# A change to a kernel

A Trainium2 kernel in Tile. Each change is traced through the code before it is run; then its result is given, and at the end why.

## The inputs

From the reference program:

~~~python
D_MODEL = 2048
BATCH = 1
SEQ = 256
DEPTH = 2
N_A = DEPTH // 2
N_B = DEPTH - N_A
POOL_WINDOWS = (2, 4, 8, 16)
N_POOL_GROUPS = len(POOL_WINDOWS)
POOL_GROUP_DIM = D_MODEL // N_POOL_GROUPS
QK_NOPE_DIM = 128
QK_ROPE_DIM = 64
V_HEAD_DIM = 128
N_HEADS = D_MODEL // V_HEAD_DIM
KV_LORA_RANK = D_MODEL // 4
Q_LORA_RANK = ((1536 * D_MODEL // 7168 + 127) // 128) * 128
Q_HEAD_DIM = QK_NOPE_DIM + QK_ROPE_DIM
SM_SCALE = Q_HEAD_DIM ** -0.5
ROPE_THETA = 10000.0
Q_BLOCK = 128
FFN_DIM = ((8 * D_MODEL // 3 + 255) // 256) * 256
N_MOD = 6
EPS = 1e-6
kernel_name = "yoco_pool_mla_adaln_trunk"
_drawn_inputs = setup_inputs
def setup_inputs(seed: int = 0) -> dict:
    key = jax.random.key(seed)
    ks = jax.random.split(key, 32)
    f32 = jnp.float32
    def nrm(k, shape, std):
        return jax.random.normal(k, shape, f32) * std
    def gain(k, shape):
        return 1.0 + 0.02 * jax.random.normal(k, shape, f32)
    D, F, H = D_MODEL, FFN_DIM, N_HEADS
    positions = (jax.random.randint(ks[2], (BATCH, 1), 0, 1024, dtype=jnp.int32)
                 + jnp.arange(SEQ, dtype=jnp.int32)[None, :])
    return {
        "x": nrm(ks[0], (BATCH, SEQ, D), 1.0),
        "c": nrm(ks[1], (BATCH, D), 1.0),
        "positions": positions,
        "mod_w": nrm(ks[3], (DEPTH, D, N_MOD * D), 0.5 * D ** -0.5),
        "mod_b": nrm(ks[4], (DEPTH, N_MOD * D), 0.02),
        "norm_mix": gain(ks[5], (DEPTH, D)),
        "norm_ffn": gain(ks[6], (DEPTH, D)),
        "pool_w": nrm(ks[7], (N_A, N_POOL_GROUPS, POOL_GROUP_DIM, POOL_GROUP_DIM), POOL_GROUP_DIM ** -0.5),
        "pool_scale": gain(ks[8], (N_A, D)),
        "kv_mod_w": nrm(ks[9], (D, 2 * D), 0.5 * D ** -0.5),
        "kv_mod_b": nrm(ks[10], (2 * D,), 0.02),
        "kv_in_norm": gain(ks[11], (D,)),
        "w_dkv": nrm(ks[12], (D, KV_LORA_RANK), D ** -0.5),
        "kv_norm": gain(ks[13], (KV_LORA_RANK,)),
        "w_uk": nrm(ks[14], (KV_LORA_RANK, H * QK_NOPE_DIM), KV_LORA_RANK ** -0.5),
        "w_uv": nrm(ks[15], (KV_LORA_RANK, H * V_HEAD_DIM), KV_LORA_RANK ** -0.5),
        "w_kr": nrm(ks[16], (D, QK_ROPE_DIM), D ** -0.5),
        "w_dq": nrm(ks[17], (N_B, D, Q_LORA_RANK), D ** -0.5),
        "q_norm": gain(ks[18], (N_B, Q_LORA_RANK)),
        "w_uq": nrm(ks[19], (N_B, Q_LORA_RANK, H * Q_HEAD_DIM), Q_LORA_RANK ** -0.5),
        "w_o": nrm(ks[20], (N_B, H * V_HEAD_DIM, D), (H * V_HEAD_DIM) ** -0.5),
        "ffn_gate": nrm(ks[21], (DEPTH, D, F), D ** -0.5),
        "ffn_up": nrm(ks[22], (DEPTH, D, F), D ** -0.5),
        "ffn_down": nrm(ks[23], (DEPTH, F, D), F ** -0.5),
        "final_norm": gain(ks[24], (D,)),
    }
def setup_inputs(seed=0):
    import zlib
    import numpy as np
    out = dict(_drawn_inputs(seed))
    spreads = {}
    factors = {'norm_mix': 8.0,
     'norm_ffn': 6.677,
     'pool_scale': 8.0,
     'kv_mod_b': 8.0,
     'kv_in_norm': 26.648,
     'kv_norm': 33.003,
     'q_norm': 26.88,
     'final_norm': 8.107}
    for name, (base, spread) in spreads.items():
        noise = np.random.default_rng([zlib.crc32(name.encode()), seed]).standard_normal(out[name].shape)
        drawn = base * np.exp(spread * noise) if base else spread * noise
        out[name] = __import__('jax').numpy.asarray(drawn.astype(out[name].dtype))
    for name, factor in factors.items():
        out[name] = (out[name] * factor).astype(out[name].dtype)
    return out
~~~

## The kernel

This version passes the check below. Parts that the changes do not touch are left out, as marked.

~~~python
from contextlib import ExitStack, nullcontext
import numpy as np
import concourse.bass as bass
import concourse.tile as tile
from concourse import mybir
from concourse._compat import with_exitstack
F32 = mybir.dt.float32
F32R = mybir.dt.float32r
I32 = mybir.dt.int32
BF16 = mybir.dt.bfloat16
AF = mybir.ActivationFunctionType
ALU = mybir.AluOpType
AX = mybir.AxisListType
P = 128
T = 256
NT = T // P
D = 2048
KD = D // P
CH = 512
ND = D // CH
F = 5632
NF = F // CH
# ... lines 23 to 26 left out
HALF = ROPE // 2
QH = NOPE + ROPE
LORA = 512
KL = LORA // P
KO = H * NOPE // CH
SCALE = QH ** -0.5
EPS = 1e-6
WINDOWS = (2, 4, 8, 16)
NEG = -1e30
MAGIC = 12582912.0
STRIP = 32
NSTRIP = P // STRIP
C_ID = 0
C_MASK = C_ID + P
C_SWAP = C_MASK + P
C_FREQ = C_SWAP + P
# ... lines 43 to 50 stand in the diff
BEGUN = 6
ASIDE = 5
FFN0_UNITS, MLA_UNITS, HEAD_UNITS, WO_UNITS, FFN1_UNITS = 95, 6, 16, 8, 60
LATE, MLA_LATE, WO_LATE = 3, 9, 3
FOLD_WAIT, GATE_WAIT = 2, 1
V_NM, V_NF, V_KVIN, V_KVN, V_QN, V_PS, V_END = 0, 32, 64, 80, 84, 88, 104
def shape_constants():
    con = np.zeros((P, C_END), np.float32)
    con[:, C_ID:C_ID + P] = np.eye(P, dtype=np.float32)
    q = np.arange(P)
    con[:, C_MASK:C_MASK + P] = np.where(q[None, :] <= q[:, None], 0.0, NEG)
    con[q, C_SWAP + (q ^ HALF)] = 1.0
    freq = (10000.0 ** (-np.arange(0, ROPE, 2, dtype=np.float64) / ROPE)).astype(np.float32)
    con[:, C_FREQ] = freq[q % HALF]
    con[:, C_FOLD:C_FOLD + P] = q[:, None] % 32 == q[None, :] % 32
# ... lines 66 to 72 stand in the diff
        lag = t[None, :] - t[:, None]
        cnt = np.minimum(t + 1, w).astype(np.float32)
        full = np.where((lag >= 0) & (lag < w), np.float32(1.0) / cnt[None, :], np.float32(0.0))
        full = (full - np.eye(T, dtype=np.float32)).astype(np.float32)
        band[:, g, :T] = full[:P]
        band[:, g, T:] = full[P:, P:]
    return con, band.reshape(P, -1)
@with_exitstack
def tile_trunk(ctx: ExitStack, tc: tile.TileContext, a: dict, out: bass.AP):
    nc = tc.nc
    sync, act, dve, pe, pool = nc.sync, nc.scalar, nc.vector, nc.tensor, nc.gpsimd
    const = ctx.enter_context(tc.tile_pool(name="const", bufs=1))
    work = ctx.enter_context(tc.tile_pool(name="work", bufs=1))
    psum = ctx.enter_context(tc.tile_pool(name="psum", bufs=8, space=bass.MemoryType.PSUM))
    dram = ctx.enter_context(tc.tile_pool(name="dram", bufs=1, space=bass.MemoryType.DRAM))
    n_names = [0]
    def nm(s):
        n_names[0] += 1
        return f"{s}_{n_names[0]}"
    def raw_t(shape, dt=F32):
        return work.tile(shape, dt, tag="raw", bufs=6, name=nm("raw"))
    def hl_t(shape, dt=F32R):
        return work.tile(shape, dt, tag="hl", bufs=6, name=nm("hl"))
    def act_t(shape, dt=F32R):
        return work.tile(shape, dt, tag="act", bufs=8, name=nm("act"))
    def t2k(shape, dt=F32):
        return work.tile(shape, dt, tag="t2k", bufs=7, name=nm("t2k"))
    def small(shape, dt=F32, bufs=4):
        return work.tile(shape, dt, tag="sm", bufs=bufs, name=nm("sm"))
    def gate_t(shape, dt=F32):
        return work.tile(shape, dt, tag="gate", bufs=1, name=nm("gate"))
    def ps_t():
        return psum.tile([P, CH], F32, tag="ps", name=nm("ps"))
    x = const.tile([P, NT, D], F32, name="x")
    xn = [act_t([P, D], F32) for _ in range(NT)]
    con = const.tile([P, C_END], F32, name="con")
    ident = con[:, C_ID:C_ID + P]
    mask = con[:, C_MASK:C_MASK + P]
    swap = con[:, C_SWAP:C_SWAP + P]
    fold = con[:, C_FOLD:C_FOLD + P]
    crow = t2k([KD, P])
    vrows = t2k([V_END, P])
    brows = t2k([5 * KD, P])
    def load_x(tok):
        sync.dma_start(xn[tok], a["x"][0, tok * P:(tok + 1) * P, :])
    def load_rows(first, name, pattern, **sizes):
        src = a[name].rearrange(pattern, q=P)
        sync.dma_start(vrows[first:first + src.shape[0]], src)
# ... lines 121 to 128 stand in the diff
    load_ahead()
    load_rows(V_NM, "norm_mix", "l (r q) -> (l r) q")
    load_ahead()
    load_rows(V_NF, "norm_ffn", "l (r q) -> (l r) q")
    load_rows(V_KVIN, "kv_in_norm", "(r q) -> r q")
    load_x(1)
    load_rows(V_KVN, "kv_norm", "(r q) -> r q")
    load_ahead()
    load_rows(V_QN, "q_norm", "l (r q) -> (l r) q")
    load_rows(V_PS, "pool_scale", "l (r q) -> (l r) q")
    load_ahead()
    sync.dma_start(brows, a["mod_b"][0, :5 * D].rearrange("(r q) -> r q", q=P))
    band = hl_t([P, len(WINDOWS), BAND_W], F32)
    sync.dma_start(band, a["band"].rearrange("p (g n) -> p g n", g=len(WINDOWS)))
    load_ahead()
    ones_r = const.tile([P, P], F32R, name="ones")
    ones = t2k([P, P])
    pool.memset(ones, 1.0)
    act.activation(ones_r, ones, AF.Copy)
    ones = ones_r.bitcast(F32)
    mhalf = const.tile([P, NT], F32, name="mhalf")
    pool.memset(mhalf, -0.5)
    front = work.tile([P, KD * (STRIP + 7) + STRIP], F32, tag="acc", bufs=2, name="front")
    s_strip = front[:, :KD * STRIP].rearrange("p (k m) -> p k m", m=STRIP)
    one_strip = front[:, KD * (STRIP + 7):]
# ... lines 154 to 160 left out
    s_col = const.tile([P, KD], F32, name="s_col")
    act.activation(s_col, cps[:, :KD], AF.Silu)
    dve.tensor_copy(s_strip[:, :, 0], s_col)
    vcol = const.tile([P, V_PS], F32, name="vcol")
    def vectors():
# ... lines 166 to 171 left out
        for i in range(5):
            dve.tensor_scalar(out=bcol[:, i], in0=bps[:, i * KD:(i + 1) * KD], scalar1=1.0 if i in (1, 4) else 0.0,
                              scalar2=None, op0=ALU.add)
    cols = const.tile([P, 10, KD], F32, name="cols")
    class Part:
        def __init__(self, w, b, done):
            self.w, self.b, self.done, self.kt = w, b, done, 0
        def unit(self):
            if self.kt == 0:
                self.acc = work.tile([P, D], F32, tag="acc", bufs=2, name=nm("acc"))
                pool.memset(self.acc, 0.0)
                sync.dma_start(self.acc[0:1, :], self.b)
            r = raw_t([P, D])
            sync.dma_start(r, self.w[self.kt * P:(self.kt + 1) * P, :])
            self.add(r)
            self.kt += 1
            if self.kt == KD:
                self.done(self.acc)
        def add(self, r):
            dve.scalar_tensor_tensor(out=self.acc, in0=r, scalar=s_col[:, self.kt:self.kt + 1],
# ... lines 192 to 205 stand in the diff
        def use(self, r):
            last = self.kt + self.rows == KD
# ... lines 208 to 221 stand in the diff
        def sum(self, weights, r, last):
            first = self.bank is None
# ... lines 224 to 240 stand in the diff
        def unit(self):
            pick = slice(self.col, self.col + CH)
            if self.kt == 0:
                self.acc = work.tile([P, 2, CH], F32, tag="acc", bufs=2, name=nm("acc"))
                pool.memset(self.acc, 0.0)
                sync.dma_start(self.acc[0:1], self.b.rearrange("o (i n) -> o i n", i=2)[:, :, pick])
            r = raw_t([P, 2, 2, CH])
            rows = self.w[self.kt * P:(self.kt + 2) * P, :].rearrange("(k p) (i n) -> p k i n", p=P, i=2)
            for k in range(2):
                sync.dma_start(r[:, k], rows[:, k, :, pick])
            for k in range(2):
# ... lines 252 to 257 stand in the diff
    def folded(acc, n, fin):
        tr = raw_t([P, n])
        dve.transpose(tr, acc)
        part = acc[:, :n // 32]
        dve.tensor_reduce(out=part, in_=tr.rearrange("p (b j) -> p b j", j=32), axis=AX.X, op=ALU.add)
        def finish():
            pt = ps_t()
            pe.matmul(pt[:, :n // 32], lhsT=fold, rhs=part, start=True, stop=True)
            v = pt[:, :n // 32].rearrange("p (k r) -> p k r", r=4)
            for r in range(4):
                rows = slice(32 * r, 32 * r + 32)
                fin(v[rows, :, r], rows)
        pending.append((FOLD_WAIT, finish))
    def to_cols_folded(fin):
        return lambda acc: folded(acc, D, fin)
    def shift_to(i):
        return to_cols_folded(lambda pt, rows: dve.tensor_copy(cols[rows, i, :], pt))
    def scale_to(i, g):
        return to_cols_folded(lambda pt, rows: dve.scalar_tensor_tensor(
            out=cols[rows, i, :], in0=pt, scalar=1.0, in1=vcol[rows, g:g + KD], op0=ALU.add, op1=ALU.mult))
    gates = {}
    def gate_to(name):
        def done(acc):
            hi, lo = gate_t([P, D], F32R), work.tile([P, D], F32R, tag="acc", bufs=2, name=nm("acc"))
            act.activation(hi, acc, AF.Copy)
            dve.tensor_tensor(out=lo, in0=acc, in1=hi.bitcast(F32), op=ALU.subtract)
            def finish():
                banks = [ps_t() for _ in range(ND)]
                for j in range(ND):
                    js = slice(j * CH, (j + 1) * CH)
                    pe.matmul(banks[j], lhsT=ones_r, rhs=hi[:, js], start=True, stop=False)
                    pe.matmul(banks[j], lhsT=ones_r, rhs=lo[:, js], start=False, stop=True)
                gates[name] = gate_t([P, D])
                for j in range(ND):
                    act.activation(gates[name][:, j * CH:(j + 1) * CH], banks[j], AF.Copy)
            pending.append((GATE_WAIT, finish))
        return done
    def mod_part(l, i, done):
        cs = slice(i * D, (i + 1) * D)
        return Part(a["mod_w"][l][:, cs], a["mod_b"][l:l + 1, cs], done)
    def kv_part(i, done):
        cs = slice(i * D, (i + 1) * D)
        return Part(a["kv_mod_w"][:, cs], a["kv_mod_b"][None, cs], done)
    C_SM0, C_AM0, C_SF0, C_AF0, C_SKV, C_AKV, C_SM1, C_AM1, C_SF1, C_AF1 = range(10)
    background = []
    def push(part, units=KD):
        background.extend([part] * units)
    def pump(n):
        for _ in range(min(n, len(background))):
            background.pop(0).unit()
    rate, credit, goal = [0.0], [0.0], [10 ** 6]
    held = [False]
    def hold():
        held[0] = True
    def release(left, units):
        held[0] = False
# ... lines 314 to 325 left out
    def flush(*ins):
        todo = [f for wait, f in pending if wait == 0 or not ins]
        pending[:] = [(wait - 1, f) for wait, f in pending if wait and ins]
# ... lines 329 to 333 left out
    def split(r, shape):
        tick()
        hi, lo = hl_t(shape), hl_t(shape)
        with tc.high_priority(offset=100):
            hi_ins = act.activation(hi, r, AF.Copy)
        with tc.high_priority(offset=100):
            lo_ins = dve.tensor_tensor(out=lo, in0=r, in1=hi.bitcast(F32), op=ALU.subtract)
        flush(hi_ins, lo_ins)
        return hi, lo
    early, w_load = {}, [None]
    def w_unit(src):
        if repr(src) in early:
            return early.pop(repr(src))
        shape = [P, KL, src.shape[1]]
        r = raw_t(shape)
        w_load[0] = sync.dma_start(r, src.rearrange("(k p) n -> p k n", p=P))
# ... lines 350 to 360 stand in the diff
        for u in range(len(tiles)):
            hi, lo = w_unit(src[u * CH:(u + 1) * CH, :])
            proj_unit(banks, tiles[u], hi, lo, u == 0, u == len(tiles) - 1)
        return banks
    ssq = [None]
    def stat_start():
        ssq[0] = work.tile([P, NT, ND], F32, tag="ssq", bufs=2, name=nm("ssq"))
    def stat_piece(tok, j, src=None):
        junk = work.tile([P, CH], BF16, tag="junk", bufs=1, name=nm("junk"))
        src = x[:, tok, :] if src is None else src
        act.activation(junk, src[:, j * CH:(j + 1) * CH], AF.Square, accum_out=ssq[0][:, tok, j:j + 1])
    def rsqrt_mean(dst, ss, n):
        v = small([P, NT])
        dve.tensor_scalar(out=v, in0=ss, scalar1=1.0 / n, scalar2=EPS, op0=ALU.mult, op1=ALU.add)
        pool.tensor_tensor(out=dst, in0=v, in1=mhalf, op=ALU.pow)
    def stat_finish():
        with tc.high_priority(offset=2000):
            ss = small([P, NT])
            dve.tensor_reduce(out=ss, in_=ssq[0], axis=AX.X, op=ALU.add)
            rstd = work.tile([P, NT], F32, tag="rstd", bufs=2, name=nm("rstd"))
            rsqrt_mean(rstd, ss, D)
        return rstd
    def scaled(rstd, j, pressing=False):
        pieces = []
        for tok in range(NT):
            xr = t2k([P, CH])
            piece, scale = x[:, tok, j * CH:(j + 1) * CH], rstd[:, tok:tok + 1]
# ... lines 388 to 394 left out
    def turned_pieces(pieces):
        pts = []
        for h2 in range(2):
            pt = ps_t().rearrange("p (k t) -> p k t", k=2)
# ... lines 399 to 405 left out
    def modulated(pts, j, c_scale, c_shift):
        flush()
        t_ = act_t([P, 2, KL, T])
        with urgent() if j == 0 else nullcontext():
            for k in range(KL):
                scale, bias = (cols[:, i, j * KL + k:j * KL + k + 1] for i in (c_scale, c_shift))
                full = t2k([P, T])
# ... lines 413 to 427 left out
    aside = {}
    def stream_aside(l):
        if l == 0:
            return
        aside[l] = dram.tile([P, NT, D], F32, name=nm("aside"))
        with tc.issue_after(w_load[0].ins):
            sync.dma_start(aside[l], x)
    class StreamEnd:
        def __init__(self, l, gate):
            self.gate = gate
            self.parts = [act_t([P, D], F32) for _ in range(NT)]
            for tok in range(NT):
                sync.dma_start(self.parts[tok], aside[l][:, tok])
            self.fn = None
            if l == DEPTH - 1:
                self.fn = act_t([P, D], F32)
                sync.dma_start(self.fn, a["final_norm"][None, :].to_broadcast([P, D]))
            for j in range(ND):
                js = slice(j * CH, (j + 1) * CH)
                for tok in range(NT):
                    part, piece = self.parts[tok][:, js], x[:, tok, js]
                    dve.tensor_tensor(out=piece, in0=piece, in1=gate[:, js], op=ALU.mult)
                    dve.tensor_tensor(out=part, in0=piece, in1=part, op=ALU.add)
        def piece(self, bank, tok, j):
            js = slice(j * CH, (j + 1) * CH)
            part, piece = self.parts[tok][:, js], x[:, tok, js]
            with urgent():
# ... lines 455 to 457 left out
                if self.fn:
                    dve.tensor_tensor(out=part, in0=piece, in1=self.fn[:, js], op=ALU.mult)
        def finish(self, tok):
            rstd = stat_finish_of(tok)
            for half in range(2):
                part = self.parts[tok][:, half * D // 2:(half + 1) * D // 2]
                if half == 0:
                    act.activation(part, part, AF.Copy, scale=rstd)
                else:
                    dve.tensor_scalar(out=part, in0=part, scalar1=rstd, scalar2=None, op0=ALU.mult)
                sync.dma_start(out[0, tok * P:(tok + 1) * P, half * D // 2:(half + 1) * D // 2], part)
    def add_gated(bank, g, tok, j):
        js = slice(j * CH, (j + 1) * CH)
        t_ = t2k([P, CH])
        with urgent():
            dve.tensor_tensor(out=t_, in0=bank, in1=g[:, js], op=ALU.mult)
            dve.tensor_tensor(out=x[:, tok, js], in0=x[:, tok, js], in1=t_, op=ALU.add)
            stat_piece(tok, j)
    GATE, UP = range(2)
    def ffn_weights(l):
# ... lines 478 to 484 stand in the diff
            hi, lo = w_unit(self.w[j * CH:(j + 1) * CH, :])
# ... lines 486 to 494 stand in the diff
                if j == 0:
                    act.activation(part, banks[tok], AF.Copy)
                else:
                    dve.tensor_tensor(out=part, in0=banks[tok], in1=part, op=ALU.add)
        def result(self):
            return [self.banks[tok] if self.held else self.part[:, tok, :] for tok in range(NT)]
    def begin(l, chunks, held):
        begun = {}
        for c in chunks:
            begun[c] = [Begun(w, c, c in held) for w in ffn_weights(l)[:2]]
            if c not in held:
                shape = [P, 2, NT, CH]
                both = gate_t(shape) if c == 1 else act_t(shape, F32)
                for i in range(2):
                    begun[c][i].part = both[:, i]
        return begun
    def ffn(l, hT, gate_name, begun, then):
        wd = ffn_weights(l)[2]
# ... lines 513 to 518 left out
        def transposed(c):
            m = act_t([P, 2, KL, T])
            for tok in range(NT):
                pt = ps_t()
# ... lines 523 to 529 left out
        def down(i):
            g = GROUPS[i]
            last = g[-1] == NF - 1
# ... lines 533 to 536 left out
            for j in range(ND):
                js = slice(j * CH, (j + 1) * CH)
                banks = [ps_t() for _ in range(NT)]
                if last and j == ND - 1:
                    hold()
                if last and j == ND - 1 and l == DEPTH - 1:
                    weights = [w_unit(wd[c * CH:(c + 1) * CH, js]) for c in g]
# ... lines 544 to 549 left out
                for c in g:
                    hi, lo = w_unit(wd[c * CH:(c + 1) * CH, js])
# ... lines 552 to 578 left out
    def rope_tables():
# ... lines 580 to 585 left out
        parts, rest = [], two_pi
# ... lines 587 to 592 left out
        for unit in (65536.0, 1.0):
# ... lines 594 to 597 left out
        angc = t2k([P, T])
        dve.tensor_scalar(out=angc, in0=ang, scalar1=float(np.pi / 2), scalar2=None, op0=ALU.add)
        dve.tensor_scalar(out=kk, in0=angc, scalar1=float(np.pi), scalar2=-two_pi, op0=ALU.is_gt, op1=ALU.mult)
        dve.tensor_tensor(out=angc, in0=angc, in1=kk, op=ALU.add)
        for t_ in (ang, angc):
            dve.tensor_scalar(out=t_, in0=t_, scalar1=3.1415925, scalar2=-3.1415925, op0=ALU.min, op1=ALU.max)
        act.activation(cos_t, angc, AF.Sin)
        act.activation(sin_t, ang, AF.Sin)
        dve.tensor_scalar(out=sin_t, in0=sin_t, scalar1=con[:, C_SIGN:C_SIGN + 1], scalar2=None, op0=ALU.mult)
    def rope_start(bank):
        t_ = t2k([P, 2, T])
        act.activation(t_[:, 0, :], bank, AF.Copy)
        return t_
    def rope_end(t_, dsts):
        pt = ps_t()
        pe.matmul(pt[:, :T], lhsT=swap, rhs=t_[:, 0, :], start=True, stop=True)
        dve.tensor_tensor(out=t_[:, 1, :], in0=pt[:, :T], in1=sin_t, op=ALU.mult)
        dve.tensor_tensor(out=t_[:, 0, :], in0=t_[:, 0, :], in1=cos_t, op=ALU.mult)
        for rows, dst in dsts:
            dve.tensor_tensor(out=dst, in0=t_[rows, 0, :], in1=t_[rows, 1, :], op=ALU.add)
# ... lines 618 to 639 stand in the diff
                todo = KD // 2 if j + 1 >= ND - late else 0
                for n, (c, which) in enumerate((c, w) for c in begun for w in (GATE, UP)):
                    if n == 2 * len(begun) - 1:
                        hT.append(hidden(j + 1, pieces))
                    begun[c][which].block(j, hT[j])
                    if n == 2 * len(begun) - 5:
                        pieces = ahead(j + 1)
                    if todo:
                        pump(1)
# ... lines 649 to 663 stand in the diff
    block = Strips(3, True, block_cols)
    pooled, flat, wp, norm = {}, {}, {}, {}
    def pool_half(g, h2):
        if h2 == 0:
            norm[g] = []
            for tok in range(NT):
                n_ = t2k([P, CH])
                dve.tensor_scalar(out=n_, in0=xn[tok][:, g * CH:(g + 1) * CH], scalar1=rstd[:, tok:tok + 1], scalar2=None,
                                  op0=ALU.mult)
                norm[g].append(n_)
            pt = ps_t()
            pe.matmul(pt[:, :T], lhsT=ones, rhs=band[:, g, :T], start=True, stop=False)
            pe.matmul(pt[:, P:T], lhsT=ones, rhs=band[:, g, T:], start=False, stop=True)
            dve.tensor_copy(flat_all[:, g, :], pt[:, :T])
        pt = ps_t().rearrange("p (k t) -> p k t", k=2)
        for i in range(2):
            for tok in range(NT):
                ks = slice(g * CH + (2 * h2 + i) * P, g * CH + (2 * h2 + i + 1) * P)
                pe.transpose(pt[:, i, tok * P:(tok + 1) * P], xn[tok][:, ks], ident)
        act.activation(xT[:, g * KL + 2 * h2:g * KL + 2 * h2 + 2, :], pt, AF.Copy)
        pt = ps_t().rearrange("p (k t) -> p k t", k=2)
# ... lines 685 to 688 left out
        act.activation(pool_all[g // 2][:, g % 2, 2 * h2:2 * h2 + 2, :], pt, AF.Copy)
    def load_pool_w(g):
        wp[g] = act_t([P, KL, CH], F32)
        sync.dma_start(wp[g], a["pool_w"][0, g].rearrange("(k p) n -> p k n", p=P))
    def pool_modulate(g):
        for k in range(KL):
            kt = g * KL + k
            sh = t2k([P, T])
            act.activation(sh, flat_all[:, g, :], AF.Copy, scale=cols[:, C_SM0, kt:kt + 1])
            d_ = pool_all[g // 2][:, g % 2, k, :]
            dve.scalar_tensor_tensor(out=d_, in0=d_, scalar=cols[:, C_AM0, kt:kt + 1], in1=sh, op0=ALU.mult, op1=ALU.add)
    mixed = {}
    ysum = [t_.rearrange("p (g k t) -> p g k t", g=2, k=KL) for t_ in xn]
    def pool_product(g, n):
        if n % 2 == 0:
            mixed[g] = ps_t().rearrange("p (n t) -> p n t", n=2)
        ns = slice(n * P, (n + 1) * P)
        for k in range(KL):
            pe.matmul(mixed[g][:, n % 2, :], lhsT=wp[g][:, k, ns], rhs=pool_all[g // 2][:, g % 2, k, :],
# ... lines 708 to 735 stand in the diff
    def turn_back(g):
        for tok in range(NT):
            pt = ps_t()
            for k in range(KL):
                pe.transpose(pt[:, k * P:(k + 1) * P], xT[:, g * KL + k, tok * P:(tok + 1) * P], ident)
            dve.tensor_copy(back[tok][:, g * CH:(g + 1) * CH], pt)
# ... lines 742 to 758 stand in the diff
            act.activation(t_[:, 0, k, :], full, AF.Copy)
            mod_ins[0] = dve.tensor_tensor(out=t_[:, 1, k, :], in0=full, in1=t_[:, 0, k, :].bitcast(F32),
                                           op=ALU.subtract)
        return t_
# ... lines 763 to 770 stand in the diff
        then(6 + i, pool_half, i // 2, i % 2)
    then(16, rope_tables)
    for g in range(ND):
# ... lines 774 to 786 stand in the diff
        back = [t_.rearrange("p g k t -> p (g k t)") for t_ in pool_all]
        stat_start()
        for tok in range(NT):
            for j in range(ND):
                stat_piece(tok, j, xn[tok])
# ... lines 792 to 806 stand in the diff
    push(kv_part(0, shift_to(C_SKV)))
    push(kv_part(1, scale_to(C_AKV, V_KVIN)))
    push(mod_part(1, 0, shift_to(C_SM1)))
    push(mod_part(1, 1, scale_to(C_AM1, V_NM + KD)))
    push(mod_part(1, 2, gate_to("mla")))
    for j in range(ND):
        push(sf_block(1, j, C_SF1, C_AF1), KD // 2)
    push(mod_part(1, 5, gate_to("ffn1")))
    n_ffn1, n_blocks, n_mix = KD, KD // 2, KD
    n_late = n_ffn1 + LATE * n_blocks
    n_all = n_ffn1 + ND * n_blocks + n_mix
    hT, begun = start_ffn(0, first, hidden_T, lambda j, parts: halves_T(j, parts), ND - 1)
    plan(n_all + MLA_LATE, FFN0_UNITS)
    def then_attention():
        w_early(a["w_dkv"][0:CH, :])
    rstd = ffn(0, hT, "ffn0", begun, then_attention)
# ... lines 823 to 825 left out
    with tc.issue_after(mod_ins[0].ins):
        release(n_all, MLA_UNITS)
        ckv = [ps_t() for _ in range(NT)]
        for j in range(ND):
# ... lines 830 to 834 left out
            hi, lo = w_unit(a["w_dkv"][j * CH:(j + 1) * CH, :])
# ... lines 836 to 854 left out
        for tok in range(NT):
# ... lines 856 to 859 left out
        t_ = act_t([P, 2, KL, T])
        nat = []
        for tok in range(NT):
# ... lines 863 to 865 left out
        for h2, pt in enumerate(turned_pieces(nat)):
# ... lines 867 to 875 left out
    def keys_values(g):
# ... lines 877 to 880 left out
        hi, lo = w_unit(a["w_uk"][:, gs])
        head_T(kT, KG, lambda h, k: hi[:, k, h * P:(h + 1) * P], lambda h, k: lo[:, k, h * P:(h + 1) * P], ckvT)
        vb = proj(a["w_uv"][:, gs], [ckvT])
        for tok in range(NT):
            act.activation(v[:, tok, :], vb[tok], AF.Copy)
        return kT, v
    def head_T(dst, n, wh, wl, t_):
        for h0 in range(0, n, 2):
            pt = ps_t().rearrange("p (h t) -> p h t", h=2)
# ... lines 890 to 915 left out
        hi, lo = w_unit(a["w_dq"][0][j * CH:(j + 1) * CH, :])
# ... lines 917 to 951 left out
        t_ = rope_start(qb[:, :T])
# ... lines 953 to 1011 left out
        hi, lo = w_unit(w_o[u * CH:(u + 1) * CH, 0:CH])
        proj_unit(ob, oT[u], hi, lo, u == 0, u == KO - 1)
    late = None
# ... lines 1015 to 1029 left out
        late = probs
# ... lines 1031 to 1041 left out
        for tok in range(NT):
            add_gated(ob[tok], gates["mla"], tok, j)
    rstd = stat_finish()
    hT, begun = start_ffn(1, modulated(turned_pieces(scaled(rstd, 0, True)), 0, C_AF1, C_SF1),
                          lambda j: scaled(rstd, j),
                          lambda j, pieces: modulated(turned_pieces(pieces), j, C_AF1, C_SF1), LATE)
# ... lines 1048 to 1056 left out
    con, band = shape_constants()
# ... lines 1058 to 1067 left out
~~~

## The check

Each version is built for the chip and then run in the instruction-level simulator with its race detector on. The run must end, and the outputs must be finite and agree with the reference within bounds. A version can fail by a data race, a semaphore race, a deadlock, NaN or inf, wrong values, a read of memory that it has not written, or a refusal by the build. The simulator fills memory that was never written with NaN and refuses most reads of bytes that still belong to an earlier tile. Tile gives a tile its slot at its first write; tiles of one tag take their slots in the order in which the code first writes them, while other ready work may be reordered; a deadlock over slots is found when the kernel is built. The race detector takes semaphore waits and drains, with what follows from them, as order. Queue order serves between TensorE's matmuls and transposes, except in the row-tile case below; on another engine it does not order a compute instruction's write after an earlier compute instruction's read, whatever the distance. It also counts as data races, when nothing orders them, two engines on one PSUM bank and 32-partition quadrant, reads included; two matmuls from different row tiles of one tiling mode into one bank and quadrant; and two Pool instructions in which different Q7 cores both read or both write the same 16 partitions, the cores being counted from each operand's start partition. A wait on an engine's compute instruction covers its earlier compute instructions. Most reads of SBUF or PSUM bytes last written under another tensor's name are refused, padding included.

## Change 1, to the kernel above

~~~diff
--- before.py
+++ after.py
@@ -43,8 +43,8 @@
 C_SIGN = C_FREQ + 1
 C_FOLD = C_SIGN + 1
 C_SEL = C_FOLD + P
-C_PAIR = C_SEL + NSTRIP
-C_END = C_PAIR + 2
+C_ALL = C_SEL + NSTRIP
+C_END = C_ALL + 1
 BAND_W = T + P
 FFN_STEPS = "p0 p1 t0 p2 t1 p3 t2 p4 p5 d0 t3 t4 p6 t5 d1 p7 t6 p8 t7 p9 t8 d2 p10 t9 t10 d3".split()
 GROUPS = ([0, 1, 2], [3, 4, 5], [6, 7, 8], [9, 10])
@@ -66,7 +66,7 @@
     con[:, C_SIGN] = np.where(q % ROPE < HALF, -1.0, 1.0)
     for i in range(NSTRIP):
         con[i * STRIP, C_SEL + i] = 1.0
-        con[i * STRIP, C_PAIR + i % 2] = 1.0
+        con[i * STRIP, C_ALL] = 1.0
     band = np.zeros((P, len(WINDOWS), BAND_W), np.float32)
     t = np.arange(T)
     for g, w in enumerate(WINDOWS):
@@ -121,8 +121,8 @@
     ahead = []
     def load_ahead():
         kt = len(ahead)
-        ahead.append(raw_t([P, 1, NSTRIP, CH]))
-        sync.dma_start(ahead[kt].rearrange("p k i n -> p (k i n)"), a["mod_w"][0, kt * P:(kt + 1) * P, :D])
+        ahead.append(raw_t([P, NSTRIP, CH]))
+        sync.dma_start(ahead[kt].rearrange("p i n -> p (i n)"), a["mod_w"][0, kt * P:(kt + 1) * P, :D])
     load_x(0)
     sync.dma_start(crow, a["c"].rearrange("b (r q) -> (b r) q", q=P))
     sync.dma_start(con, a["con"])
@@ -192,14 +192,16 @@
                                      in1=self.acc, op0=ALU.mult, op1=ALU.add)
     class Strips:
         def __init__(self, i, pair, done, aside=()):
-            self.aside, self.acc, self.bank = aside, None, None
-            self.n, self.rows, self.done, self.kt = (2, 2, done, 0) if pair else (NSTRIP, 1, done, 0)
-            w = a["mod_w"][0][:, i * D:(i + self.rows) * D]
-            self.w = w.rearrange("(k p) (i n) -> p k i n", p=P, i=2)[:, :, :, :CH] if pair else                 w.rearrange("(k p) (i n) -> p k i n", p=P, i=NSTRIP)
+            self.aside, self.acc, self.bank, self.done, self.kt = aside, None, None, done, 0
+            self.rows = NSTRIP if pair else 1
+            w = a["mod_w"][0][:, i * D:(i + 1 + pair) * D]
+            self.w = w.rearrange("(k p) (i n) -> p k i n", p=P, i=2)[:, :, :, :CH // 2] if pair else \
+                w.rearrange("(k p) (i n) -> p k i n", p=P, i=NSTRIP)
         def load(self):
-            r = raw_t([P, self.rows, self.n, CH])
+            r = raw_t([P, NSTRIP, CH])
             for k in range(self.rows):
-                sync.dma_start(r[:, k], self.w[:, self.kt + k])
+                dst = r[:, k].rearrange("p (i n) -> p i n", i=2) if self.rows > 1 else r
+                sync.dma_start(dst, self.w[:, self.kt + k])
             return r
         def unit(self):
             self.use(self.load())
@@ -208,14 +210,14 @@
             if self.kt in self.aside:
                 s_ = s_col[:, self.kt:self.kt + 1]
                 if self.acc is None:
-                    self.acc = work.tile([P, 1, NSTRIP, CH], F32, tag="acc", bufs=2, name=nm("acc"))
+                    self.acc = work.tile([P, NSTRIP, CH], F32, tag="acc", bufs=2, name=nm("acc"))
                     dve.tensor_scalar(out=self.acc, in0=r, scalar1=s_, scalar2=None, op0=ALU.mult)
                 else:
                     dve.scalar_tensor_tensor(out=self.acc, in0=r, scalar=s_, in1=self.acc, op0=ALU.mult, op1=ALU.add)
             else:
-                self.sum(lambda k: s_strip[:, self.kt + k, :], r, last and self.acc is None)
+                self.sum(lambda m: s_strip[:, self.kt + m % self.rows, :], r, last and self.acc is None)
             if last and self.acc is not None:
-                self.sum(lambda k: one_strip, self.acc, True)
+                self.sum(lambda m: one_strip, self.acc, True)
             self.kt += self.rows
             if self.kt == KD:
                 self.done(self.columns())
@@ -224,17 +226,15 @@
             if first:
                 self.bank = ps_t()
             for m in range(NSTRIP):
-                k, i = m // self.n, m % self.n
-                pe.matmul(self.bank[m * STRIP:(m + 1) * STRIP, :], lhsT=weights(k), rhs=r[:, k, i, :], start=first, stop=last)
+                pe.matmul(self.bank[m * STRIP:(m + 1) * STRIP, :], lhsT=weights(m), rhs=r[:, m], start=first, stop=last)
         def columns(self):
             rows = t2k([P, CH])
             act.activation(rows, self.bank, AF.Copy)
-            pick = con[:, C_SEL:C_SEL + NSTRIP] if self.rows == 1 else con[:, C_PAIR:C_PAIR + 2]
-            pt = ps_t()
+            pick = con[:, C_SEL:C_SEL + NSTRIP] if self.rows == 1 else con[:, C_ALL:C_ALL + 1]
+            n, pt = pick.shape[1], ps_t()
             for b in range(KL):
-                pe.matmul(pt[:, b * self.n:(b + 1) * self.n], lhsT=rows[:, b * P:(b + 1) * P], rhs=pick, start=True,
-                          stop=True)
-            return pt[:, :KL * self.n].rearrange("p (b i) -> p i b", i=self.n)
+                pe.matmul(pt[:, b * n:(b + 1) * n], lhsT=rows[:, b * P:(b + 1) * P], rhs=pick, start=True, stop=True)
+            return pt[:, :KL * n].rearrange("p (b i) -> p i b", i=n)
     class BlockPart:
         def __init__(self, w, b, col, done):
             self.w, self.b, self.col, self.done, self.kt = w, b, col, done, 0
@@ -252,6 +252,24 @@
                 dve.scalar_tensor_tensor(out=self.acc, in0=r[:, k], scalar=s_col[:, self.kt + k:self.kt + k + 1],
                                          in1=self.acc, op0=ALU.mult, op1=ALU.add)
             self.kt += 2
+            if self.kt == KD:
+                self.done(self.acc)
+    class HalfPart:
+        def __init__(self, w, b, col, done):
+            self.w = w.rearrange("(k p) (i n) -> p k i n", p=P, i=2)[:, :, :, col:col + CH // 2]
+            self.b, self.done, self.kt = b.rearrange("o (i n) -> o i n", i=2)[:, :, col:col + CH // 2], done, 0
+        def unit(self):
+            if self.kt == 0:
+                self.acc = work.tile([P, 2, CH // 2], F32, tag="acc", bufs=2, name=nm("acc"))
+                pool.memset(self.acc, 0.0)
+                sync.dma_start(self.acc[0:1], self.b)
+            r = raw_t([P, KL, 2, CH // 2])
+            for k in range(KL):
+                sync.dma_start(r[:, k], self.w[:, self.kt + k])
+            for k in range(KL):
+                dve.scalar_tensor_tensor(out=self.acc, in0=r[:, k], scalar=s_col[:, self.kt + k:self.kt + k + 1],
+                                         in1=self.acc, op0=ALU.mult, op1=ALU.add)
+            self.kt += KL
             if self.kt == KD:
                 self.done(self.acc)
     pending = []
@@ -350,11 +368,12 @@
         return split(r, shape)
     def w_early(src):
         early[repr(src)] = w_unit(src)
-    def proj_unit(banks, t_, hi, lo, first, last, toks=range(NT)):
+    def proj_unit(banks, t_, hi, lo, first, last, toks=range(NT), k0=0):
         for part in [[tok] for tok in toks] if last else [toks]:
-            order = [(w, i, k, tok) for w, i in ((hi, 0), (hi, 1), (lo, 0)) for k in range(KL) for tok in part]
+            order = [(w, i, k, tok) for w, i in ((hi, 0), (hi, 1), (lo, 0)) for k in range(hi.shape[1])
+                     for tok in part]
             for n, (w, i, k, tok) in enumerate(order):
-                pe.matmul(banks[tok], lhsT=t_[:, i, k, tok * P:(tok + 1) * P], rhs=w[:, k, :],
+                pe.matmul(banks[tok], lhsT=t_[:, i, k0 + k, tok * P:(tok + 1) * P], rhs=w[:, k, :],
                           start=first and n < len(part), stop=last and n >= len(order) - len(part))
     def proj(src, tiles):
         banks = [ps_t() for _ in range(NT)]
@@ -478,7 +497,7 @@
         return a["ffn_gate"][l], a["ffn_up"][l], a["ffn_down"][l]
     class Begun:
         def __init__(self, w, c, held):
-            self.w, self.c, self.held, self.part = w[:, c * CH:(c + 1) * CH], c, held, None
+            self.w, self.c, self.held, self.part, self.later = w[:, c * CH:(c + 1) * CH], c, held, None, 0
         def block(self, j, t_):
             if not self.held or j == 0:
                 self.banks = [ps_t() for _ in range(NT)]
@@ -486,9 +505,16 @@
             ends = not self.held
             proj_unit(self.banks, t_, hi, lo, ends or j == 0, ends or j == ND - 1)
             if not self.held:
-                pending.append((0, lambda banks=self.banks: self.gather(banks, j)))
+                pending.append((0, lambda banks=self.banks: self.gather(banks, j + self.later)))
                 if j == ND - 1:
                     flush()
+        def half(self, h, t_, hi, lo):
+            if not self.held or h == 0:
+                self.banks = [ps_t() for _ in range(NT)]
+            ends = not self.held
+            proj_unit(self.banks, t_, hi, lo, ends or h == 0, ends, k0=h * KL // 2)
+            if not self.held:
+                pending.append((0, lambda banks=self.banks: self.gather(banks, h)))
         def gather(self, banks, j):
             for tok in range(NT):
                 part = self.part[:, tok, :]
@@ -618,22 +644,26 @@
     xT = x.rearrange("p t d -> p (t d)").rearrange("p (k t) -> p k t", t=T)
     krT = const.tile([P, 2, T], F32, name="krT")
     rstd_b = krT[:, 0, :]
-    def sf_block(l, j, cshift, cscale):
-        g0 = V_NF + l * KD + j * KL
-        kt = slice(j * KL, (j + 1) * KL)
+    def sf_block(l, j, cshift, cscale, half=False):
+        kt = slice(j * KL + (KL // 2 if half else 0), (j + 1) * KL)
+        n = kt.stop - kt.start
         def fin(v, rows):
-            dve.tensor_copy(cols[rows, cshift, kt], v[:, :KL])
-            dve.scalar_tensor_tensor(out=cols[rows, cscale, kt], in0=v[:, KL:], scalar=1.0,
-                                     in1=vcol[rows, g0:g0 + KL], op0=ALU.add, op1=ALU.mult)
+            dve.tensor_copy(cols[rows, cshift, kt], v[:, :n])
+            dve.scalar_tensor_tensor(out=cols[rows, cscale, kt], in0=v[:, n:], scalar=1.0,
+                                     in1=vcol[rows, V_NF + l * KD + kt.start:V_NF + l * KD + kt.stop], op0=ALU.add,
+                                     op1=ALU.mult)
         def done(acc):
-            folded(acc.rearrange("p i n -> p (i n)"), 2 * CH, fin)
+            folded(acc.rearrange("p i n -> p (i n)"), 2 * n * P, fin)
         cs = slice(3 * D, 5 * D)
-        return BlockPart(a["mod_w"][l][:, cs], a["mod_b"][l:l + 1, cs], j * CH, done)
+        part = HalfPart if half else BlockPart
+        return part(a["mod_w"][l][:, cs], a["mod_b"][l:l + 1, cs], kt.start * P, done)
     def start_ffn(l, first, ahead, hidden, late):
         begun = begin(l, range(BEGUN), (0,))
         hT = [first]
         with tc.issue_after(mod_ins[0].ins):
-            for j in range(ND - 1):
+            if l == 0:
+                hT.append(first_halves(begun, first))
+            for j in range(l == 0, ND - 1):
                 if l == 0 and j == 1:
                     for tok in range(NT):
                         sync.dma_start(aside[0][:, tok], back[tok])
@@ -649,15 +679,42 @@
                         todo -= 1
                 pump(todo)
         return hT, begun
+    def half_unit(c, h):
+        shape = [P, 2, KL // 2, CH]
+        r = raw_t(shape)
+        for i, w in enumerate(ffn_weights(0)[:2]):
+            rows = w[h * CH // 2:(h + 1) * CH // 2, c * CH:(c + 1) * CH]
+            w_load[0] = sync.dma_start(r[:, i], rows.rearrange("(k p) n -> p k n", p=P))
+        return r, shape
+    FIRST_PUMPS = (2, 1, 1, 1, 1, 2), (2, 2, 0, 0, 0, 0)
+    def first_halves(begun, t_):
+        for h in range(2):
+            for c in begun:
+                if h == 1 and c == BEGUN - 1:
+                    after = halves_T(1, ahead)
+                hi, lo = first_unit if h + c == 0 else split(*half_unit(c, h))
+                if h == 0 and c == BEGUN - 1:
+                    halves_T(0, hidden_T(0, 1), 1, t_)
+                for i in range(2):
+                    begun[c][i].half(h, t_, hi[:, i], lo[:, i])
+                if h == 0 and c < 2:
+                    turn_back(2 + c)
+                if h == 1 and c == BEGUN - 3:
+                    ahead = hidden_T(1)
+                pump(FIRST_PUMPS[h][c])
+        for c in begun:
+            for b in begun[c]:
+                b.later = 1
+        return after
     def with_bias(dst, v, i, factor=None):
-        kt = slice(0, v.shape[1] * KL)
-        col = lambda t_: t_[:, kt].rearrange("p (i b) -> p i b", b=KL)
+        n = v.shape[1] * v.shape[2]
+        col = lambda t_: t_[:, :n].rearrange("p (i b) -> p i b", b=v.shape[2])
         dve.tensor_tensor(out=col(dst), in0=v, in1=col(bcol[:, i]), op=ALU.add)
         if factor is not None:
             dve.tensor_tensor(out=col(dst), in0=col(dst), in1=col(factor), op=ALU.mult)
     def block_cols(v):
-        with_bias(cols[:, C_SF0, :], v[:, 0:1], 3)
-        with_bias(cols[:, C_AF0, :], v[:, 1:2], 4, vcol[:, V_NF:V_NF + KD])
+        with_bias(cols[:, C_SF0, :], v[:, :, :2], 3)
+        with_bias(cols[:, C_AF0, :], v[:, :, 2:], 4, vcol[:, V_NF:V_NF + KD])
     shift = Strips(0, False, lambda v: with_bias(cols[:, C_SM0, :], v, 0))
     scale = Strips(1, False, lambda v: with_bias(cols[:, C_AM0, :], v, 1, vcol[:, V_NM:V_NM + KD]))
     gate = Strips(2, False, lambda v: with_bias(gm_col, v, 2, ps_col), range(0, KD - 2, 2))
@@ -708,28 +765,22 @@
                       start=k == 0, stop=k == KL - 1)
         if n % 2 == 1:
             act.activation(ysum[g // 2][:, g % 2, n - 1:n + 1, :], mixed[g], AF.Copy)
+    squares = {}
     def mix_in(g):
         for h2 in range(2):
             for k in range(2 * h2, 2 * h2 + 2):
                 kt = g * KL + k
                 dve.scalar_tensor_tensor(out=xT[:, kt, :], in0=ysum[g // 2][:, g % 2, k, :], scalar=gm_col[:, kt:kt + 1],
                                          in1=xT[:, kt, :], op0=ALU.mult, op1=ALU.add)
-            pair = xT[:, g * KL + 2 * h2:g * KL + 2 * h2 + 2, :]
-            if g + h2 == 0:
-                act.activation(squares, pair, AF.Square)
-            else:
-                sq = t2k([P, 2, T])
-                act.activation(sq, pair, AF.Square)
-                late.append(lambda sq=sq: dve.tensor_tensor(out=squares, in0=squares, in1=sq, op=ALU.add))
-                if len(late) > 1:
-                    late.pop(0)()
-    late = []
-    def norm_sums():
-        late.pop()()
-        for tok in range(NT):
-            for k in range(2):
-                pe.matmul(total[:, tok:tok + 1], lhsT=squares[:, k, tok * P:(tok + 1) * P], rhs=ones[:, 0:1],
-                          start=tok + k == 0, stop=tok + k == 2)
+            sq = t2k([P, 2, T])
+            act.activation(sq, xT[:, g * KL + 2 * h2:g * KL + 2 * h2 + 2, :], AF.Square)
+            squares[g, h2] = sq
+    def norm_sums(g):
+        for k in range(KL):
+            for tok in range(NT):
+                pe.matmul(total[:, tok:tok + 1], lhsT=squares[g, k // 2][:, k % 2, tok * P:(tok + 1) * P],
+                          rhs=ones[:, 0:1], start=g + k + tok == 0, stop=g == ND - 1 and k == KL - 1 and tok == NT - 1)
+    def norm_finish():
         rsqrt_mean(rstd_x1, total[:, :NT], D)
         for tok in range(NT):
             dve.tensor_scalar(out=diag[:, tok, :], in0=ident, scalar1=rstd_x1[:, tok:tok + 1], scalar2=None, op0=ALU.mult)
@@ -742,17 +793,18 @@
     def norm_spread():
         pe.matmul(total[:, T:], lhsT=ones, rhs=diag.rearrange("p t q -> p (t q)"), start=True, stop=True)
         act.activation(rstd_b, total[:, T:], AF.Copy)
-    def hidden_T(j):
+    def hidden_T(j, h=None):
         parts = []
-        for k in range(KL):
+        for k in range(KL) if h is None else range(h * 2, h * 2 + 2):
             if k % 2 == 0:
                 both = t2k([P, 2, T])
             dve.tensor_tensor(out=both[:, k % 2, :], in0=xT[:, j * KL + k, :], in1=rstd_b, op=ALU.mult)
             parts.append(both[:, k % 2, :])
         return parts
-    def halves_T(j, parts):
-        t_ = act_t([P, 2, KL, T])
-        for k, full in enumerate(parts):
+    def halves_T(j, parts, h=0, t_=None):
+        t_ = act_t([P, 2, KL, T]) if t_ is None else t_
+        for n, full in enumerate(parts):
+            k = n + h * 2
             kt = j * KL + k
             scale, bias = (cols[:, i, kt:kt + 1] for i in (C_AF0, C_SF0))
             act.activation(full, full, AF.Identity, scale=scale, bias=bias)
@@ -763,8 +815,7 @@
     after = {}
     def then(n, f, *args):
         after.setdefault(n, []).append((f, args))
-    first = []
-    units = [shift] * KD + [scale] * KD + [gate] * KD + [block] * (KD // 2)
+    units = [shift] * KD + [scale] * KD + [gate] * KD + [block] * (KD // NSTRIP)
     n_mix, n_block = 2 * KD, 3 * KD
     then(0, vectors)
     for i in range(2 * ND):
@@ -774,13 +825,9 @@
         then(n_mix - 8 + 2 * g, load_pool_w, g)
         then(n_mix - 1 + 3 * g - (g > 0), pool_modulate, g)
         for q in range(4):
-            then(n_mix + 1 + 4 * g + q, pool_product, g, q)
-        then(n_block - (g < ND - 1), mix_in, g)
-        then(n_block + 1 + g, turn_back, g)
-    then(n_block + 3, norm_sums)
-    then(n_block + 5, norm_spread)
-    then(n_block + 5, lambda: first.append(hidden_T(0)))
-    then(n_block + 4, lambda: w_early(ffn_weights(0)[GATE][0:CH, 0:CH]))
+            then(min(n_mix + 4 * g + q, n_block - 2), pool_product, g, q)
+        then(n_block - 1, mix_in, g)
+        then(n_block + g, norm_sums, g)
     with tc.manual_schedule():
         flat_all = hl_t([P, len(WINDOWS), T], F32)
         pool_all = [act_t([P, 2, KL, T], F32) for _ in range(2)]
@@ -792,15 +839,25 @@
         rstd = stat_finish()
         for n, part in enumerate(units):
             if n == n_block - 1:
-                squares, diag, total, rstd_x1 = t2k([P, 2, T]), t2k([P, NT, P]), ps_t(), small([P, NT])
+                diag, total, rstd_x1 = t2k([P, NT, P]), ps_t(), small([P, NT])
+            if n == n_block + 2:
+                r, shape = half_unit(0, 0)
             if n < len(ahead):
                 part.use(ahead[n])
             else:
                 part.unit()
             for f, args in after.get(n, ()):
                 f(*args)
-        first = halves_T(0, first[0])
+        norm_finish()
+        hi, lo = first_unit = hl_t(shape), hl_t(shape)
+        act.activation(hi, r, AF.Copy)
+        norm_spread()
+        first = halves_T(0, hidden_T(0, 0))
+        dve.tensor_tensor(out=lo, in0=r, in1=hi.bitcast(F32), op=ALU.subtract)
+        for g in range(2):
+            turn_back(g)
     aside[0] = dram.tile([P, NT, D], F32, name=nm("aside"))
+    push(sf_block(0, 0, C_SF0, C_AF0, True), KD // KL)
     for j in range(1, ND):
         push(sf_block(0, j, C_SF0, C_AF0), KD // 2)
     push(mod_part(0, 5, gate_to("ffn0")))
~~~

### Trace

1. Hunks in order.
- Constants: `C_PAIR` (2 columns) becomes `C_ALL` (1 column).
- `load_ahead` tiles become `[P, NSTRIP, CH]`.
- `Strips` in pair mode now takes 4 k rows of two 256-column pieces. `sum` and `columns` are reindexed.
- `HalfPart` is new and uses tags acc and raw.
- `proj_unit` gains `k0` and takes its k count from `hi.shape[1]`.
- `Begun` gains `half` and `later`.
- `sf_block` gains `half`.
- `start_ffn` calls `first_halves` for layer 0. `half_unit` and `FIRST_PUMPS` are new.
- `with_bias` and `block_cols` are resized.
- `mix_in` keeps its squares in t2k tiles. `norm_sums(g)` accumulates in `total`, and `norm_finish` is split off.
- `hidden_T` and `halves_T` take a half.
- The `then` table and the tail of the manual block change, and a half `sf_block(0, 0)` is pushed.

2. Strips in pair mode. `self.w` is `[P, 16, 2, 256]`. `r[:, k]` has 512 elements, viewed as (2, 256), so the DMA shapes agree. For m=0..3, `m % self.rows` is m, so strip m receives row block kt+m; trips run at kt=0, 4, 8 and 12, and `last` holds at 12. Strip m lands on partitions 32m. The `C_ALL` column has ones at 0, 32, 64 and 96, so the four strips sum. `pt[:, b:b+1]` for b=0,1 is shift and for b=2,3 is scale, which matches `v[:, :, :2]` and `v[:, :, 2:]`. With rows=1, m % 1 = 0 and the destination is the whole `r`, as before. `with_bias` uses n=2 for the block and n=16 for the others. Indices are right.

3. HalfPart. With `half`, kt is slice(2, 4), n=2 and the column is 256. The accumulator is 512 wide. `folded` gets 512, giving 16 block sums and v of `[P, 4, 4]`. `v[:, :2]` is shift and `v[:, 2:]` is scale, written to columns 2 and 3. Four units reach kt=16. The memset covers all of acc before the bias DMA to row 0. Nothing unwritten is read.

4. Are columns 2 and 3 of C_SF0/C_AF0 traced before `halves_T(0, hidden_T(0, 1), 1, t_)`? The pumps for h=0 are 2, 1, 1, so the four HalfPart units end after c=2 and the fold is pending with wait 2. The split at c=3 makes it 1, the split at c=4 makes it 0, and the split at c=5 runs it. The read stands just after that split. Closed, with no margin to spare.

5. The same for block 1. Pumps 1, 1, 2 and then 2, 2 give 8 units, done after h=1, c=1. The splits at c=2 and c=3 count down and c=4 runs the fold. `halves_T(1, ahead)` is at c=5. The read comes after it. `ahead` and `after` are locals, both assigned before use.

6. Accumulation in `Begun`. For held c=0: h=0 starts, h=1 continues, blocks 1 and 2 continue, and a later block with j=3 stops. For the others, gather 0 copies and gather 1 adds. `later` only matters for j=0, which layer 0 no longer calls. `range(True, 3)` gives 1 and 2. `t_` is read at k=0,1 after those are written, and at k=2,3 in h=1 after they are written.

7. PSUM banks in `first_halves`. Held chunk 0 has 4 banks and chunk 1 takes 4 more, with gathers still pending. `turn_back(3)` asks for a ninth. The gathers are traced at the c=2 split and do not depend on `turn_back`. This stretch is outside the manual block, so ready ACT and DVE work may be placed first. The fold before the c=4 gathers has the same form. Both waits can be satisfied. Act slots: two pool_all, first, four partials and `after` make 8 of 8, and the aside DMAs free two before the next.

8. `total` bits. `start` is true only at g=k=tok=0. It clears the bank's bits, so column 1's first matmul finds its bit clear and overwrites, as the Trainium skill's page "PSUM — Partial Sum Buffer" states for two groups in one bank. Later matmuls add. `norm_spread` starts afresh at columns 256..511 after DVE has read columns 0 and 1. Sums are correct.

9. Pool order. Products of g=3 fall at 44, 45, 46, 46. `pool_modulate` is at 31, 34, 37, 40, ahead of products at 32, 36, 40, 44; at 40 the modulate of g=3 does not touch the product of g=2. All `mix_in` calls fall at 47, after the gate's `done`. Data order holds.

10. t2k slots for the squares. `sq = t2k([P, 2, T])` is written twice per `mix_in`, and all four `mix_in` calls are at `n_block - 1` = 47. That makes eight tiles. Their only readers are `norm_sums(g)` at 48, 49, 50 and 51. The tag has `bufs=7`. Even with every other t2k tile free, squares[0,0] to squares[3,0] fill seven slots. The write of squares[3,1] needs squares[0,0] released, and its last reader is in `norm_sums(0)`, one unit later. The removed code kept one `squares` tile and at most two pending `sq` tiles, so it never reached this.

11. Can a reorder resolve step 10? On the queues alone it could. ACT would wait, while PE could run unit 48 and `norm_sums(0)`, neither of which needs squares[3,1]. But the code is inside `with tc.manual_schedule():`, whose name says that the written order is kept. In that order the eighth first write meets seven slots whose releases all lie behind instructions not yet placed. The printed lines do not show whether manual order is global or per engine. If global, the build finds a slot deadlock.

12. The tail. `half_unit(0, 0)` at 50 holds one raw tile among six. `first_unit` takes two hl slots after band and flat_all are done. `columns()` at 51 needs one t2k slot, freed by `norm_sums(0)` to `norm_sums(2)`. `diag` is written after that. These fit.

13. Weighing. Indices, pump counts, accumulation flags and bank use all close. The one break is eight live squares against seven t2k slots, in a block of fixed order. The forecast is a deadlock over slots at build. If manual order binds only each engine's own queue, the version would pass.

Verdict before the run: it deadlocks (chance of passing: 42 in 100).

### Result

The version passed the check. It also gave the right result on a Trainium2 chip.

## Why change 1 passed

A near version read memory that it had not written, or went out of bounds:

~~~text
RuntimeError: Attempt to read data for sbuf tensor cols_112 (id: 25) accessed memory that's uninitialized
~~~

From that version to this one:

~~~diff
--- before.py
+++ after.py
@@ -687,13 +687,13 @@
             w_load[0] = sync.dma_start(r[:, i], rows.rearrange("(k p) n -> p k n", p=P))
         return r, shape
-    FIRST_PUMPS = (1, 1, 1, 1, 1, 2), (2, 2, 1, 0, 0, 0)
+    FIRST_PUMPS = (2, 1, 1, 1, 1, 2), (2, 2, 0, 0, 0, 0)
     def first_halves(begun, t_):
         for h in range(2):
             for c in begun:
-                if h == 0 and c == BEGUN - 1:
-                    halves_T(0, hidden_T(0, 1), 1, t_)
                 if h == 1 and c == BEGUN - 1:
                     after = halves_T(1, ahead)
                 hi, lo = first_unit if h + c == 0 else split(*half_unit(c, h))
+                if h == 0 and c == BEGUN - 1:
+                    halves_T(0, hidden_T(0, 1), 1, t_)
                 for i in range(2):
                     begun[c][i].half(h, t_, hi[:, i], lo[:, i])
~~~

The tightest place is the read of `cols` by `halves_T(0, hidden_T(0, 1), 1, t_)`. `block_cols` fills only columns 0 and 1 of C_SF0 and C_AF0; columns 2 and 3 come from the four units of `sf_block(0, 0, C_SF0, C_AF0, True)`. Its `folded` queues `finish` with `FOLD_WAIT` 2, so two flushes count down and the third runs it.

With `FIRST_PUMPS` starting 2, 1, 1, the fourth unit ends after c=2. The splits at c=3, c=4 and c=5 give 1, 0, run, and the read now stands after the c=5 split. Block 1's eight units end after h=1, c=1; the c=4 split runs its fold, before `halves_T(1, ahead)` at c=5.

The near version pumps 1, 1, 1, 1, so unit four ends after c=3, and it reads before the c=5 split: only one flush has passed. That fits "cols_112 ... uninitialized"; the message names no columns. Either edit alone would still leave the fold unrun (not run). Its block 1 would also end only after h=1, c=2, too late for its read.

The rule, write traced before read, comes from the code and the message. The eight squares in seven t2k slots also build: the eighth write waits for `norm_sums(0)`, whose inputs do not depend on it.

The trace in hindsight. Steps 10, 11 and 13 carried the forecast. The count was right: `then(n_block - 1, mix_in, g)` makes eight `sq` tiles against `bufs=7`. The error was treating one global order inside `with tc.manual_schedule():` as the likely reading, from the name alone. Step 11 had already found the printed facts that break a cycle: the eighth square is an ACT write, it waits for PE reads in `norm_sums(0)`, and neither those reads nor unit 48's matmuls need it. The pass shows that this wait did not make the build fail; that order is kept per engine is the likely reason, not shown by a message.

Step 9 misplaces `pool_modulate`: `n_mix - 1 + 3 * g - (g > 0)` gives 31, 33, 36, 39, not 31, 34, 37, 40. Its conclusion stands, since the products begin at 32, 36, 40 and 44. Steps 4 and 5 counted the real risk correctly, but step 13 gave it no weight.

To carry over. When deferred writes are counted down by flushes, count units and flushes up to each read of their result. When more tiles than slots are live, call it a deadlock only after finding a dependency or a fixed order (such as an engine's own order inside `with tc.manual_schedule():`) that leads from the freeing reader back to the waiting write.
